# Two adaptively normalised layers with differential, dilated and stick-breaking attention

A Trainium2 kernel in raw Bass, and a series of changes to it. Each change is traced through the code, then its result is given.

The kernel runs two layers over 256 tokens, each as 80 projection steps on TensorE, interleaved with transposes, attention scores and value products at fixed step numbers. The sync engine streams modulation and weight pieces into seven `raw` slots. ScalarE rounds each weight piece into one of eight `w_hi` slots and VectorE subtracts that part from the raw piece into `w_lo`, so that `mm3` can form a product from three matmuls. ScalarE and VectorE also empty the PSUM banks, do the norms, softmax, stick-breaking and gates, and update `xs`, while GpSimd builds the distance biases of maps 8 to 15. All order between engines comes from counted semaphores, whose thresholds are mostly worked out in Python from the step tables.

## The inputs

The reference program's inputs, by name, type and shape:

~~~text
x: float32 [1, 256, 1024]
c: float32 [1, 1024]
norm_w: float32 [2, 1024]
w_mod: float32 [2, 1024, 3072]
b_mod: float32 [2, 3072]
w_in: float32 [2, 1024, 4096]
w_out: float32 [2, 1024, 1024]
a_q_norm: float32 [1, 64]
a_k_norm: float32 [1, 64]
a_lambda: float32 [1, 4, 64]
a_subln: float32 [1, 128]
b_q_norm: float32 [1, 64]
b_k_norm: float32 [1, 64]
c_q_norm: float32 [1, 64]
c_k_norm: float32 [1, 64]
~~~

## The kernel

This version passes the check below. Parts that the changes do not touch are left out, as marked.

~~~python
import math
from contextlib import ExitStack
import concourse.bass as bass
from concourse import mybir
F32 = mybir.dt.float32
F32R = mybir.dt.float32r
BF16 = mybir.dt.bfloat16
ALU = mybir.AluOpType
ACT = mybir.ActivationFunctionType
AX = mybir.AxisListType
P = 128
D = 1024
S = 256
LAYERS = 2
KB = D // P
HD = 64
EPS = 1e-6
SCALE = HD ** -0.5
MASKED = 1e30
LAMBDA_INIT = 0.8 - 0.6 * math.exp(-0.3 * 0)
CH = 512
RAW = 7
PIECES = 8
MAPW = 384
K1, Q1, V1, K2, Q2, V2, G1, G2, O0, O1 = range(10)
W_GROUP = (1, 0, 2, 5, 4, 6, 3, 7)
STEPS = 80
PIECES_OF = 40
def steps_of(layer):
    out = []
    if layer == 0:
        out += [(c, p, s) for p in range(4) for c in (K1, Q1, V1) for s in range(2)]
    else:
        out += [(c, p, s) for s in range(2) for c in (K1, Q1) for p in range(4)]
        out += [(V1, p, s) for p in range(4) for s in range(2)]
    out += [(c, p, s) for c in (K2, Q2, V2, G1, G2) for p in range(4) for s in range(2)]
    out += [(c, p, s) for s in range(2) for ps in ((0, 1), (2, 3)) for c in (O0, O1) for p in ps]
    return out
STEP = [steps_of(layer) for layer in range(LAYERS)]
PIECE = {}
FIRST, LAST = [], []
# ... lines 42 to 48 left out
ORDER = sorted(PIECE, key=PIECE.get)
def done_at(layer, c, side):
    return STEPS * layer + max(g for g, (cc, p, s) in enumerate(STEP[layer]) if (cc, s) == (c, side))
def tiles_done(layer, g):
    return [(c, s) for c in range(10) for s in range(2) if done_at(layer, c, s) == STEPS * layer + g - 1]
def by_columns(layer, c):
    return c in (G1, G2) or layer == 1 and c in (K2, Q2)
def normed(layer, c):
    return c in ((K1, Q1, K2, Q2) if layer == 0 else (K1, Q1))
def hi_at(n):
    if n < 12:
        return FIRST[n] - 6
    return max(FIRST[n] - 8, LAST[n - PIECES] + 1)
def pieces_hi(layer, g):
    return [n for n in range(len(FIRST)) if hi_at(n) == STEPS * layer + g]
def pieces_lo(layer, g):
    return pieces_hi(layer, g - 1) if g else pieces_hi(layer - 1, STEPS - 1) if layer else []
RING = [{K1: 0, Q1: 1, V1: 2, K2: 0, Q2: 1, V2: 0, G1: 1, G2: 0, O0: 1, O1: 2},
        {K1: 0, Q1: 1, V1: 0, K2: 1, Q2: 0, V2: 1, G1: 0, G2: 1, O0: 0, O1: 2}]
def freed_by_scalar(layer, c):
    return c in (V1, V2) or layer == 1 and c in (K2, Q2)
FREED = [[(layer, c, s) for layer in range(LAYERS) for c, s in
          [(c, s) for c in range(8) for s in range(2)] + [(c, s) for s in range(2) for c in (O0, O1)]
          if freed_by_scalar(layer, c) == scalar and not normed(layer, c)] for scalar in range(2)]
def frees(layer, c, side):
    return FREED[freed_by_scalar(layer, c)].index((layer, c, side)) + 1
def before_in_bank(layer, c, side):
    was = [(la, cc) for la, cc, s in ((la, cc, s) for la in range(LAYERS) for cc in range(10) for s in (side,))
           if RING[la][cc] == RING[layer][c] and (la, cc) < (layer, c)]
    return (*was[-1], side) if was else None
TURN_QK = [{K1: (22, 23), Q1: (24, 25), K2: (36, 37), Q2: (43, 44)}, {K1: (15, 16), Q1: (20, 21)}]
PAIRS = 12
PAIR_AT = [27 + 4 * j for j in range(4)] + [46 + 4 * j for j in range(4)] + [STEPS + 23 + 4 * j for j in range(4)]
SUBLN_AT = (52, 53)
STICK_AT, STICK_EVERY = 42, 5
X_SQUARE, X_SEED, X_AT = (70, 72, 78, 80), (73, 81), (74, 83)
FIRST_AT = (-1, -1, 5, 11)
SHIFT, SCALED, GATE = range(3)
FIRST_MODS = [[(0, kind, k) for k in (2 * p, 2 * p + 1) for kind in (SCALED, SHIFT)] for p in range(4)]
LATER_MODS = ([(0, GATE, k) for k in range(KB)] + [(1, kind, k) for kind in (SCALED, SHIFT) for k in range(KB)]
              + [(1, GATE, k) for k in range(KB)])
MOD_AT = [25 + 2 * i for i in range(24)] + [STEPS + 24 + 4 * i for i in range(8)]
GATE_ROWS = (42, STEPS + 56)
H_AT = (0, 6, 12)
NORMS = [(0, K1), (0, Q1), (0, K2), (0, Q2), (0, "subln"), (1, K1), (1, Q1)]
PARTS = [2, 4, 6, 8, 9, 11, 13]
def squared(n, s):
    return n - 5 + 2 * s + 10 if n >= 5 else PARTS[n] if n == 4 else PARTS[n] - 1 + s
def pairs_at(layer, g, lag=0):
    return [j for j in range(PAIRS) if PAIR_AT[j] + lag == STEPS * layer + g]
def group(j):
    return j // 4
def pv_lag(j):
    return 6 if group(j) == 0 else 7
def sticks_at(layer, g, lag=0):
    i, r = divmod(g - lag - STICK_AT, STICK_EVERY)
    return [i] if layer == 1 and r == 0 and 0 <= i < 4 else []
def turned_at(layer, g):
    out = [("qk", layer, c, s) for c, at in TURN_QK[layer].items() for s in range(2) if at[s] == g]
    out += [("subln", i) for i in range(2) if layer == 0 and SUBLN_AT[i] == g]
    out += [("probs", j, 1) for j in pairs_at(layer, g, 4) if group(j) == 0]
    out += [("probs", j, o) for o in range(2) for j in pairs_at(layer, g, 4 + o) if group(j)]
    out += [("x", t) for t in range(2) if X_AT[t] == STEPS * layer + g]
    out += [("first", p) for p in (0, 2) if FIRST_AT[p] == STEPS * layer + g]
    return out
def mixed_at(layer, g):
    at = STEPS * layer + g
    out = [("pair", j) for j in range(PAIRS) if PAIR_AT[j] + pv_lag(j) == at]
    out += [("stick", i) for i in sticks_at(layer, g, 6)]
    out += [("gate", layer, c) for c in range(2) if GATE_ROWS[layer] + c == at]
    out += [("first", p) for p in (1, 3) if FIRST_AT[p] == at]
    out += [("x", t) for t in range(2) if X_AT[t] == at]
    return out
TURNED = [key for layer in range(LAYERS) for g in range(-1 if layer == 0 else 0, STEPS) for key in turned_at(layer, g)]
MIXED = [key for layer in range(LAYERS) for g in range(-1 if layer == 0 else 0, STEPS) for key in mixed_at(layer, g)]
def turned_by_scalar(key):
    return key[0] != "x"
def mixed_by_scalar(key):
    return True
def turned_free(key):
    return sum(turned_by_scalar(k) == turned_by_scalar(key) for k in TURNED[:TURNED.index(key) + 1])
def mixed_free(key):
    return sum(mixed_by_scalar(k) == mixed_by_scalar(key) for k in MIXED[:MIXED.index(key) + 1])
R_C, R_NORM, R_BMOD = 0, KB, KB + LAYERS * KB
R_QK = R_BMOD + LAYERS * 3 * KB
R_SUBLN = R_QK + 6
ROWS = R_SUBLN + 1
C_ID, C_TRI, C_NEG = (P * i for i in range(3))
C_DIST, C_CAUSAL, C_DIL = (P * 3 + S * i for i in range(3))
C_INV = P * 3 + S * 3
CONSTS = C_INV + 16
V_A, V_B, V_NW = 0, 2 * KB, 4 * KB
V_QK = 6 * KB
V_SUBLN = V_QK + 6
V_CACT = V_SUBLN + 1
V_TMP = V_CACT + KB
V_LAM = V_TMP + 8
V_EPS = V_LAM + 8
V_ONE = V_EPS + 1
V_MOD = V_ONE + 1
V_N = V_MOD + LAYERS * 3 * KB
def slope(j, o):
    return 2.0 ** (-2 * (j + 1)) if group(j) == 0 else 2.0 ** (-(2 * (j % 4) + o + 1))
def program(nc, x, w_mod, w, a_lambda, vectors, consts, out):
    with ExitStack() as ctx:
        def sb(name, shape, dt=F32):
            return ctx.enter_context(nc.sbuf_tensor(name, shape, dt))
        def bank(name):
            return ctx.enter_context(nc.psum_tensor(name, [P, 512], F32))
        def sem(name):
            return ctx.enter_context(nc.semaphore(name))
# ... lines 160 to 202 left out
        score = [bank("score0"), bank("score1")]
        turned = bank("turned")
        mixed = bank("mixed")
        def bank_of(layer, c, side):
            return (proj + score)[2 * RING[layer][c] + side]
        raw_full = [sem(f"raw_full{i}") for i in range(RAW)]
        x_in, vec_in, lam_in, cst_in = (sem(n) for n in ("x_in", "vec_in", "lam_in", "cst_in"))
        id_in = sem("id_in")
        cols_T, cols_ok = sem("cols_T"), sem("cols_ok")
        act_c, vec_c = sem("act_c"), sem("vec_c")
        exact_ok, masks_ok = sem("exact_ok"), sem("masks_ok")
        hi_done, lo_done, step_ok = sem("hi_done"), sem("lo_done"), sem("step_ok")
        free_act, free_dve = sem("free_act"), sem("free_dve")
        turn_ok, turn_act, turn_dve = sem("turn_ok"), sem("turn_act"), sem("turn_dve")
        mix_ok, mix_act, mix_dve = sem("mix_ok"), sem("mix_act"), sem("mix_dve")
        mod_done, ab_ok, gate_col = sem("mod_done"), sem("ab_ok"), sem("gate_col")
        c_T, c_ok = sem("c_T"), sem("c_ok")
        x_sq, x_ln, x_seed, x_seed2, x_sum, x_rms, xn_ok = (
            sem(n) for n in ("x_sq", "x_ln", "x_seed", "x_seed2", "x_sum", "x_rms", "xn_ok"))
        h_pre, h_hi_ok, h_ok = sem("h_pre"), sem("h_hi_ok"), sem("h_ok")
        sq_ok, ms_ok, n_ln, n_seed, n_seed2, rn_ok, qn_ok = (
            sem(n) for n in ("sq_ok", "ms_ok", "n_ln", "n_seed", "n_seed2", "rn_ok", "qn_ok"))
        bias_a, bias_ok = sem("bias_a"), sem("bias_ok")
        score_ok, logit_ok, exp_ok, inv_ok, prob_ok = (
            sem(n) for n in ("score_ok", "logit_ok", "exp_ok", "inv_ok", "prob_ok"))
        stick_ok, d_abs, d_exp, d_ln, d_sp, d_hi, sp_ok, d_tri, d_a = (
            sem(n) for n in ("stick_ok", "d_abs", "d_exp", "d_ln", "d_sp", "d_hi", "sp_ok", "d_tri", "d_a"))
        g_abs, g_exp, g_ln, g_sig, g_gate = (sem(n) for n in ("g_abs", "g_exp", "g_ln", "g_sig", "g_gate"))
        y_ok, y_hi_ok, y_lo_ok = sem("y_ok"), sem("y_hi_ok"), sem("y_lo_ok")
        upd, out_ok, stored = sem("upd"), sem("out_ok"), sem("stored")
        dve_step = sem("dve_step")
        mods = [m for group_ in FIRST_MODS for m in group_] + LATER_MODS
        loads = []
        for p in range(4):
            loads += [("mod", m) for m in FIRST_MODS[p]] + [("w", n) for n in range(3 * p, 3 * p + 3)]
        later = [(hi_at(n), 1, ("w", n)) for n in range(12, len(FIRST))]
        later += [(at - 1, 0, ("mod", m)) for at, m in zip(MOD_AT, LATER_MODS)]
        loads += [key for _, _, key in sorted(later)]
        place = {key: i for i, key in enumerate(loads)}
        def raw_tile(key):
            return raw[:, place[key] % RAW, :, :]
        def wait_raw(eng, key):
            eng.wait_ge(raw_full[place[key] % RAW], 16 * (place[key] // RAW + 1))
        def wait_step(eng, at):
            eng.wait_ge(step_ok, at + 1)
        def wait_turned(eng, key):
            eng.wait_ge(turn_ok, TURNED.index(key) + 1)
        def wait_mixed(eng, key):
            eng.wait_ge(mix_ok, MIXED.index(key) + 1)
        block = ctx.enter_context(nc.Block())
        @block.sync
        def _(sp):
            sp.dma_start(rows[:, :], vectors).then_inc(vec_in, 16)
            sp.dma_start(cst[:, C_ID:C_ID + P], consts[:, C_ID:C_ID + P]).then_inc(id_in, 16)
            sp.dma_start(xs[:, :, :], x[0].rearrange("(t p) f -> p t f", p=P)).then_inc(x_in, 16)
            for i, key in enumerate(loads):
                if i >= RAW:
                    was = loads[i - RAW]
                    if was[0] == "mod":
                        sp.wait_ge(mod_done, mods.index(was[1]) + 1)
                    else:
                        sp.wait_ge(lo_done, was[1] + 1)
                whence = w_mod[mods.index(key[1])] if key[0] == "mod" else w[key[1]]
                sp.dma_start(raw_tile(key), whence.rearrange("p (k n) -> p k n", k=2)).then_inc(raw_full[i % RAW], 16)
                if key == ("w", 2):
                    sp.dma_start(lam, a_lambda.rearrange("a i d -> a (i d)").broadcast_to([P, 4 * HD])
                                 .rearrange("p (i d) -> p i d", i=4)).then_inc(lam_in, 16)
                if key == ("w", 11):
                    sp.dma_start(cst[:, C_TRI:], consts[:, C_TRI:]).then_inc(cst_in, 16)
            for i, (t, c) in enumerate((t, c) for t in range(2) for c in range(2)):
                sp.wait_ge(out_ok, i + 1)
                sp.dma_start(out[0, t * P:(t + 1) * P, c * CH:(c + 1) * CH],
                             xs[:, t, c * CH:(c + 1) * CH]).then_inc(stored, 16)
            sp.wait_ge(stored, 64)
        @block.scalar
        def _(act):
            act.preload_act_table_set("natural_log_exp_and_others")
            def rms_seed(ms, y0, t, ln_sem, seed_sem, seed2_sem, n):
                nc.scalar.activation(y0, ms, ACT.Ln, bias=v[:, V_EPS:V_EPS + 1]).then_inc(ln_sem, 1)
                act.wait_ge(ln_sem, n)
                nc.scalar.activation(y0, y0, ACT.Exp, scale=-0.5).then_inc(seed_sem, 1)
                act.wait_ge(seed_sem, n)
                nc.scalar.activation(t, y0, ACT.Square).then_inc(seed2_sem, 1)
            def split_hi(n):
                wait_raw(act, ("w", n))
                if n >= PIECES:
                    wait_step(act, LAST[n - PIECES])
                nc.scalar.activation(w_hi[:, n % PIECES, :, :], raw_tile(("w", n)), ACT.Copy).then_inc(hi_done, 1)
            def h_hi(n, blocks, ts):
                act.wait_ge(h_pre, n - 4)
                nc.scalar.activation(hy_hi[:, blocks, ts], y[:, blocks, ts], ACT.Copy).then_inc(h_hi_ok, 1)
            def square_x(tile, t, cs, junk):
                nc.scalar.activation(junk, xs[:, t, cs], ACT.Square, scale=D ** -0.5,
                                     accum_out=x_ms[:, tile:tile + 1]).then_inc(x_sq, 1)
            def first_blocks(p):
                split_hi(3 * p)
                key, b = ("first", p), (turned, mixed)[p % 2]
                freed = (turn_act, mix_act)[p % 2]
                (wait_turned, wait_mixed)[p % 2](act, key)
                act.wait_ge(ab_ok, p + 1)
                for i in range(2):
                    k = 2 * p + i
                    j = nc.scalar.activation(y[:, k, :], b[:, i * S:(i + 1) * S], ACT.Identity,
                                             scale=v[:, V_A + k:V_A + k + 1], bias=v[:, V_B + k:V_B + k + 1])
                j.then_inc(freed, 1)
                act.wait_ge(freed, (turned_free, mixed_free)[p % 2](key))
                nc.scalar.activation(hy_hi[:, 2 * p:2 * p + 2, :], y[:, 2 * p:2 * p + 2, :], ACT.Copy).then_inc(h_hi_ok, 1)
                for n in range(3 * p + 1, 3 * p + 3):
                    split_hi(n)
            act.wait_ge(cols_ok, 1)
            nc.scalar.activation(v[:, V_CACT:V_CACT + KB], cols[:, R_C:R_C + KB], ACT.Exp, scale=-1.0).then_inc(act_c, 1)
            act.wait_ge(x_in, 16)
            square_x(0, 0, slice(0, D), junk[0])
            act.wait_ge(c_T, 1)
            nc.scalar.activation(c_rows[:, 0:CH], proj[0][:, :], ACT.Copy).then_inc(c_ok, 1)
            act.wait_ge(x_sq, 1)
            act.wait_ge(x_sum, 1)
            rms_seed(x_ms[:, 0:2], x_y[:, 0:2], x_t[:, 0:2], x_ln, x_seed, x_seed2, 1)
            act.wait_ge(c_T, 2)
            nc.scalar.activation(c_rows[:, CH:], proj[1][:, :], ACT.Copy).then_inc(c_ok, 1)
            act.wait_ge(x_rms, 1)
            nc.scalar.activation(xn[:, 0, :], xs[:, 0, :], ACT.Copy, scale=x_t[:, 0:1]).then_inc(xn_ok, 1)
            first_blocks(0)
            act.wait_ge(vec_c, 2)
            nc.scalar.activation(v[:, V_LAM + 2:V_LAM + 4], v[:, V_LAM:V_LAM + 2], ACT.Exp).then_inc(act_c, 1)
            def take_turned(key):
                wait_turned(act, key)
                if key[0] == "qk":
# ... lines 331 to 334 left out
                    nc.scalar.activation(to[:, grp, :, s * P:(s + 1) * P],
                                         turned[:, :].rearrange("p (a s) -> p a s", a=4), ACT.Copy,
                                         scale=v[:, w_col:w_col + 1]).then_inc(turn_act, 1)
                elif key[0] == "subln":
                    i = key[1]
                    nc.scalar.activation(y[:, 2 * i:2 * i + 2, :], turned[:, :].rearrange("p (a s) -> p a s", a=2),
                                         ACT.Copy, scale=v[:, V_SUBLN:V_SUBLN + 1]).then_inc(turn_act, 1)
                elif key[0] == "probs":
                    _, j, o = key
                    if j >= 2:
                        wait_mixed(act, ("pair", j - 2))
                    nc.scalar.activation(probsT[:, (2 * j + o) % 4, :], turned[:, 0:MAPW], ACT.Copy).then_inc(turn_act, 1)
            def take_mixed(key):
                if key[0] == "gate":
                    c = key[2]
                    wait_mixed(act, key)
                    nc.scalar.activation(gate[:, c * CH:(c + 1) * CH], mixed[:, :], ACT.Copy).then_inc(mix_act, 1)
                elif key[0] == "pair":
                    j = key[1]
# ... lines 354 to 359 left out
                    else:
                        blk = j if group(j) == 1 else j - 8
                        nc.scalar.activation(y[:, blk, :], mixed[:, 0:S], ACT.Copy).then_inc(mix_act, 1)
                elif key[0] == "stick":
                    wait_mixed(act, key)
                    nc.scalar.activation(y[:, 4 + key[1], :], mixed[:, 0:S], ACT.Copy).then_inc(mix_act, 1)
            def exp_map(j, o):
                M = 2 * j + o
# ... lines 368 to 376 left out
            def scale_map(j, o):
                M = 2 * j + o
                act.wait_ge(inv_ok, M - 7)
                for tile, cs in enumerate((slice(0, P), slice(P, MAPW))):
                    i = nc.scalar.activation(probs[:, M % 4, cs], probs[:, M % 4, cs], ACT.Copy,
                                             scale=stat[:, M % 4, 4 + tile:5 + tile])
                i.then_inc(prob_ok, 1)
            def norm_seed(n, width):
                act.wait_ge(ms_ok, squared(n, 1))
                if n >= 2:
                    act.wait_ge(qn_ok, PARTS[n - 2])
                rms_seed(n_ms[:, n % 2, 0:width], n_y[:, n % 2, 0:width], n_t[:, n % 2, 0:width],
                         n_ln, n_seed, n_seed2, n + 1)
            def take_tile(layer, c, s):
                b = bank_of(layer, c, s)
                wait_step(act, done_at(layer, c, s))
                if c in (V1, V2):
                    nc.scalar.activation(val[:, int(c == V2), s, :], b[:, :], ACT.Copy).then_inc(free_act, 1)
                elif normed(layer, c):
                    n = NORMS.index((layer, c))
                    if n:
                        act.wait_ge(ms_ok, squared(n - 1, s))
                    if n == 5:
                        act.wait_ge(upd, 4)
                    nc.scalar.activation(sq[:, s, :], b[:, :], ACT.Square, scale=HD ** -0.5).then_inc(sq_ok, 1)
                elif c in (K2, Q2):
                    to, f = (kT, 1.0) if c == K2 else (qT, SCALE)
                    nc.scalar.activation(to[:, 1, 2 * s:2 * s + 2, :], b[:, :].rearrange("p (a s) -> p a s", a=2),
                                         ACT.Copy, scale=f).then_inc(free_act, 1)
                elif c in (G1, G2):
                    n = 4 * layer + 2 * (c - G1) + s
                    g = gt[:, s, :]
                    if n >= 2:
                        act.wait_ge(y_ok, n - 1)
                    nc.scalar.activation(g, b[:, :], ACT.Abs).then_inc(g_abs, 1)
                    act.wait_ge(g_abs, n + 1)
                    nc.scalar.activation(g, g, ACT.Exp, scale=-1.0).then_inc(g_exp, 1)
                    act.wait_ge(g_exp, n + 1)
                    nc.scalar.activation(g, g, ACT.Ln, bias=1.0).then_inc(g_ln, 1)
            for layer in range(LAYERS):
                for g in range(STEPS):
# ... lines 418 to 430 left out
                    for t in range(2):
# ... lines 432 to 435 left out
                        if at == X_AT[t] + 1:
# ... lines 437 to 444 left out
                            act.wait_ge(turn_dve, turned_free(("x", t)))
                            nc.scalar.activation(hy_hi[:, 0:4, ts], y[:, 0:4, ts], ACT.Copy).then_inc(h_hi_ok, 1)
                            act.wait_ge(mix_act, mixed_free(("x", t)))
                            nc.scalar.activation(hy_hi[:, 4:8, ts], y[:, 4:8, ts], ACT.Copy).then_inc(h_hi_ok, 1)
                    for j in pairs_at(layer, g, 1):
                        exp_map(j, 0)
# ... lines 451 to 461 left out
                    for i in sticks_at(layer, g, 1):
# ... lines 463 to 467 left out
                        act.wait_ge(d_abs, 2 * i + 2)
                        nc.scalar.activation(logits[:, :, :], logits[:, :, :], ACT.Exp, scale=-1.0).then_inc(d_exp, 1)
                        act.wait_ge(d_exp, i + 1)
                        nc.scalar.activation(logits[:, :, :], logits[:, :, :], ACT.Ln, bias=1.0).then_inc(d_ln, 1)
                    for i in sticks_at(layer, g, 3):
# ... lines 473 to 475 left out
                        slots = slice(2 * (i % 2), 2 * (i % 2) + 2)
                        nc.scalar.activation(sp_hi[:, :, :], probs[:, slots, :], ACT.Copy).then_inc(d_hi, 1)
                    for c, s in tiles_done(layer, g):
                        if c < O0:
                            take_tile(layer, c, s)
                    for n, (la, c) in enumerate(NORMS):
                        if c != "subln" and done_at(la, c, 1) + 2 == at:
                            norm_seed(n, 16)
                        if c == "subln" and at == SUBLN_AT[0] - 5:
                            act.wait_ge(mix_act, mixed_free(("pair", 3)))
                            act.wait_ge(ms_ok, PARTS[3])
                            nc.scalar.activation(sq[:, :, :], gt[:, :, :], ACT.Square, scale=P ** -0.5).then_inc(sq_ok, 1)
                        if c == "subln" and at == SUBLN_AT[0] - 4:
                            norm_seed(n, 8)
                    for c in (G1, G2):
                        for s in range(2):
# ... lines 492 to 495 left out
                            if done_at(layer, c, s) + 3 == at:
# ... lines 497 to 500 left out
                                to = 8 + blk if c == G1 else blk
                                nc.scalar.activation(hy_hi[:, to:to + 2, :], y[:, blk:blk + 2, :], ACT.Copy).then_inc(y_hi_ok, 1)
                    if at == 20:
                        act.wait_ge(cst_in, 16)
                        nc.scalar.activation(exact[:, :, :], cst[:, C_TRI:C_NEG + P].rearrange("p (a b) -> p a b", a=2),
                                             ACT.Copy).then_inc(exact_ok, 1)
                    for n in pieces_hi(layer, g):
                        if n >= 12:
                            split_hi(n)
        @block.vector
        def _(dve):
            steps = [0]
            def link(ins):
                steps[0] += 1
                ins.then_inc(dve_step, 1)
                dve.wait_ge(dve_step, steps[0])
            def col(i, n=1):
                return v[:, i:i + n]
            def split_lo(n):
                dve.wait_ge(hi_done, n + 1)
                nc.vector.tensor_tensor(w_lo[:, n % PIECES, :, :], raw_tile(("w", n)),
                                        w_hi[:, n % PIECES, :, :], ALU.subtract).then_inc(lo_done, 1)
            def refine(ms, y0, t, link_last=True):
                link(nc.vector.scalar_tensor_tensor(out=t, in0=ms, scalar=EPS, in1=t, op0=ALU.add, op1=ALU.mult))
                return nc.vector.scalar_tensor_tensor(out=t, in0=t, scalar=-3.0, in1=y0, op0=ALU.add, op1=ALU.mult)
# ... lines 526 to 535 left out
            def take_scale(layer, k, n):
                b, o, m = R_BMOD + 3 * KB * layer + k, KB * layer + k, V_MOD + 3 * KB * layer + k
                dve.wait_ge(mod_done, 2 * (k + 2) if layer == 0 else 16 + 24)
                nc.vector.tensor_tensor(col(V_B + o, n), col(m, n), cols[:, b:b + n], ALU.add)
                link(nc.vector.tensor_tensor(col(V_TMP, n), col(m + KB, n), cols[:, b + KB:b + KB + n], ALU.add))
                nc.vector.scalar_tensor_tensor(out=col(V_A + o, n), in0=col(V_TMP, n), scalar=1.0,
                                               in1=col(V_NW + o, n), op0=ALU.add, op1=ALU.mult).then_inc(ab_ok, 1)
            def take_gate(layer):
                b, m = R_BMOD + 3 * KB * layer + 2 * KB, V_MOD + 3 * KB * layer + 2 * KB
                dve.wait_ge(mod_done, 16 + (8 if layer == 0 else 32))
                nc.vector.tensor_tensor(col(m, KB), col(m, KB), cols[:, b:b + KB], ALU.add).then_inc(gate_col, 1)
            def first_blocks(p):
                for m in FIRST_MODS[p]:
                    take_mod(m)
                take_scale(0, 2 * p, 2)
                split_lo(3 * p)
                h_lo(p + 1, slice(2 * p, 2 * p + 2), slice(0, S))
                for n in range(3 * p + 1, 3 * p + 3):
                    split_lo(n)
            def h_lo(n, blocks, ts):
                dve.wait_ge(h_hi_ok, n)
                nc.vector.tensor_tensor(hy_lo[:, blocks, ts], y[:, blocks, ts], hy_hi[:, blocks, ts],
                                        ALU.subtract).then_inc(h_ok, 1)
# ... lines 559 to 573 left out
            nc.vector.tensor_tensor_reduce(out=junk[1], in0=xs[:, 1, :], in1=xs[:, 1, :], scale=1.0 / D, scalar=0.0,
                                           op0=ALU.mult, op1=ALU.add, accum_out=x_ms[:, 1:2]).then_inc(x_sum, 1)
            dve.wait_ge(x_seed2, 1)
            refine(x_ms[:, 0:2], x_y[:, 0:2], x_t[:, 0:2]).then_inc(x_rms, 1)
# ... lines 578 to 588 left out
            def logits_of(j, o):
                M = 2 * j + o
# ... lines 591 to 605 left out
            def normalise(j, o):
                M = 2 * j + o
# ... lines 608 to 617 left out
                    link(nc.vector.scalar_tensor_tensor(out=st[:, 6:8], in0=st[:, 4:6], scalar=col(V_LAM + 4),
                                                        in1=stat[:, (M - 1) % 4, 2:4], op0=ALU.mult, op1=ALU.mult))
                for tile, cs in enumerate((slice(0, P), slice(P, MAPW))):
                    if group(j) == 0:
                        i = nc.vector.scalar_tensor_tensor(
                            out=probs[:, M % 4, cs], in0=probs[:, M % 4, cs], scalar=st[:, 6 + tile:7 + tile],
                            in1=probs[:, (M - 1) % 4, cs], op0=ALU.mult, op1=ALU.add)
                    else:
                        i = nc.vector.tensor_scalar_mul(probs[:, M % 4, cs], probs[:, M % 4, cs],
                                                        st[:, 4 + tile:5 + tile])
                i.then_inc(prob_ok, 1)
            def sum_squares(n, s, heads, width):
                dve.wait_ge(sq_ok, squared(n, s))
                src = sq[:, :, :].rearrange("p a b -> p (a b)") if width == P else sq[:, s, :]
                if n >= 2:
                    dve.wait_ge(n_seed2, n - 1)
                nc.vector.reduce_sum(n_ms[:, n % 2, heads * s:heads * s + heads],
                                     src.rearrange("p (h d) -> p h d", h=heads), axis=AX.X).then_inc(ms_ok, 1)
            def norm_scale(n, width, of=None):
                dve.wait_ge(n_seed2, n + 1)
                t = n_t[:, n % 2, 0:width]
                link(refine(n_ms[:, n % 2, 0:width], n_y[:, n % 2, 0:width], t))
                if of is not None:
                    for s in range(2):
                        i = nc.vector.tensor_tensor(t[:, 8 * s:8 * s + 8], t[:, 8 * s:8 * s + 8], of, ALU.mult)
                    link(i)
                return t
            def norm_tiles(n):
# ... lines 646 to 650 left out
                for s in range(2):
                    if n:
                        was = NORMS[n - 1] if n != 5 else NORMS[3]
                        wait_turned(dve, ("qk", *was, s))
                    nc.vector.tensor_tensor(qn[:, s, :].rearrange("p (h d) -> p h d", h=8),
                                            bank_of(layer, c, s)[:, :].rearrange("p (h d) -> p h d", h=8),
# ... lines 657 to 682 left out
            def update_x(layer, c, s):
                half, wide = c - O0, slice(CH * (c - O0), CH * (c - O0) + CH)
                wait_step(dve, done_at(layer, c, s))
                nc.vector.tensor_tensor(sq[:, half, :], bank_of(layer, c, s)[:, :], gate[:, wide],
                                        ALU.mult).then_inc(free_dve, 1)
                dve.wait_ge(free_dve, frees(layer, c, s))
                nc.vector.tensor_tensor(xs[:, s, wide], xs[:, s, wide], sq[:, half, :],
                                        ALU.add).then_inc(upd if layer == 0 else out_ok, 1)
            for layer in range(LAYERS):
                for g in range(STEPS + layer):
# ... lines 693 to 740 left out
                    for i in sticks_at(layer, g, 2):
# ... lines 742 to 746 left out
                        for o in range(2):
                            nc.vector.scalar_tensor_tensor(
                                out=probs[:, (2 * i + o) % 4, :], in0=score[o][:, 0:MAPW], scalar=0.0,
                                in1=logits[:, o, :], op0=ALU.max, op1=ALU.add).then_inc(d_sp, 1)
                    for c in (G1, G2):
                        for s in range(2):
                            for lag in (2, 3, 4):
                                if done_at(layer, c, s) + lag == at:
                                    gate_tile(layer, c, s, lag)
                    if at == 44:
                        nc.vector.tensor_scalar_mul(mask_id[:, :], ident, MASKED)
                        nc.vector.tensor_copy(mask_tri[:, :], tri).then_inc(masks_ok, 1)
                    for n in pieces_lo(layer, g):
                        if n >= 12:
                            split_lo(n)
                    for i, m in enumerate(LATER_MODS):
                        if MOD_AT[i] == at:
                            take_mod(m)
                            if m == (0, GATE, KB - 1) or m == (1, GATE, KB - 1):
                                take_gate(m[0])
                            if m == (1, SHIFT, KB - 1):
                                take_scale(1, 0, KB)
                    for t in range(2):
                        if at == X_SQUARE[2 * t + 1]:
                            dve.wait_ge(x_sq, 2 * t + 3)
                            nc.vector.tensor_tensor(x_ms[:, 2 * t:2 * t + 1], x_ms[:, 2 * t:2 * t + 1],
                                                    x_ms[:, 2 * t + 1:2 * t + 2], ALU.add).then_inc(x_sum, 1)
                        if at == X_SEED[t]:
                            dve.wait_ge(x_seed2, 2 + t)
                            dve.wait_ge(x_sum, 2 + t)
                            link(refine(x_ms[:, 2 * t:2 * t + 1], x_y[:, t:t + 1], x_t[:, t:t + 1]))
                            nc.vector.tensor_scalar_mul(xn[:, t, :], xs[:, t, :], x_t[:, t:t + 1]).then_inc(xn_ok, 1)
        @block.gpsimd
        def _(pool):
            pool.wait_ge(cst_in, 16)
            wait_turned(pool, ("qk", 0, Q2, 1))
            for M in range(8, 16):
                if M >= 12:
                    pool.wait_ge(logit_ok, M - 3)
                b = bias[:, M % 4, :]
                nc.gpsimd.tensor_scalar(b, dist, slope(M // 2, M % 2), 0.0, ALU.mult, ALU.add).then_inc(bias_a, 1)
                pool.wait_ge(bias_a, M - 7)
                nc.gpsimd.tensor_tensor(b, b, dilated, ALU.add).then_inc(bias_ok, 1)
        @block.tensor
        def _(pe):
            def mm(o, a, b, start, stop):
                return nc.tensor.matmul(o, a, b, start=start, stop=stop, skip_group_check=True)
            def mm3(o, a_hi, a_lo, b_hi, b_lo, start, stop):
                mm(o, a_hi, b_hi, start, False)
                mm(o, a_hi, b_lo, False, False)
                return mm(o, a_lo, b_hi, False, stop)
            def turned_left(key):
                i = TURNED.index(key)
                if i:
                    was = TURNED[i - 1]
                    pe.wait_ge(turn_act if turned_by_scalar(was) else turn_dve, turned_free(was))
            def mixed_left(key):
                i = MIXED.index(key)
                if i:
                    was = MIXED[i - 1]
                    pe.wait_ge(mix_act if mixed_by_scalar(was) else mix_dve, mixed_free(was))
            def turn_norm(layer, c, s):
                key = ("qk", layer, c, s)
                pe.wait_ge(qn_ok, PARTS[NORMS.index((layer, c))] - 1 + s)
                turned_left(key)
                for b in range(4):
                    i = nc.tensor.transpose(turned[:, b * P:(b + 1) * P], qn[:, s, b * P:(b + 1) * P], ident)
                i.then_inc(turn_ok, 1)
            def turn_subln(i):
                pe.wait_ge(qn_ok, PARTS[4])
                turned_left(("subln", i))
                for h in range(2):
                    for t in range(2):
                        b = 2 * h + t
                        s = nc.tensor.transpose(turned[:, b * P:(b + 1) * P], y_tok[:, 2 * i + h, t, :], ident)
                s.then_inc(turn_ok, 1)
            def turn_probs(j, o):
                pe.wait_ge(prob_ok, 2 * j + o + 1)
                turned_left(("probs", j, o))
                for b in range(3):
                    i = nc.tensor.transpose(turned[:, b * P:(b + 1) * P], probs[:, (2 * j + o) % 4, b * P:(b + 1) * P], ident)
                i.then_inc(turn_ok, 1)
            def turn_x(t):
                pe.wait_ge(xn_ok, 3 + t)
                turned_left(("x", t))
                for k in range(4):
                    i = nc.tensor.transpose(turned[:, k * P:(k + 1) * P], xn[:, t, k * P:(k + 1) * P], ident)
                i.then_inc(turn_ok, 1)
            def mix_x(t):
                mixed_left(("x", t))
                for k in range(4):
                    i = nc.tensor.transpose(mixed[:, k * P:(k + 1) * P], xn[:, t, (4 + k) * P:(5 + k) * P], ident)
                i.then_inc(mix_ok, 1)
            def two_heads(grp, blk, slots):
                pair = [(mixed[HD * o:HD * o + HD, :], slice(HD * (2 * blk + o), HD * (2 * blk + o + 1)), probsT[:, slots[o], :])
                        for o in range(2)]
                for o, f, pT in pair:
                    mm(o[:, 0:S], val[:, grp, 0, f], pT[:, 0:S], True, False)
                for o, f, pT in pair:
                    i = mm(o[:, P:S], val[:, grp, 1, f], pT[:, S:MAPW], False, True)
                i.then_inc(mix_ok, 1)
# ... lines 848 to 863 left out
            def mix_sticks(i):
                pe.wait_ge(d_a, 2 * i + 2)
                if i == 0:
                    pe.wait_ge(free_act, frees(1, V2, 1))
                mixed_left(("stick", i))
                two_heads(1, i, [(2 * i + o) % 4 for o in range(2)])
            def gate_rows(layer, c):
                key = ("gate", layer, c)
                pe.wait_ge(gate_col, layer + 1)
                mixed_left(key)
                for i in range(4):
                    m = V_MOD + 3 * KB * layer + 2 * KB + 4 * c + i
                    j = mm(mixed[:, i * P:(i + 1) * P], v[:, m:m + 1].broadcast_to([P, P]), ident, i == 0, True)
                j.then_inc(mix_ok, 1)
            def first_turn(p):
                key, b = ("first", p), (turned, mixed)[p % 2]
                if FIRST_AT[p] >= 0:
                    (turned_left, mixed_left)[p % 2](key)
                for a in range(2):
                    for t in range(2):
                        s = nc.tensor.transpose(b[:, a * S + t * P:a * S + (t + 1) * P],
                                                xn[:, t, (2 * p + a) * P:(2 * p + a + 1) * P], ident)
                s.then_inc((turn_ok, mix_ok)[p % 2], 1)
# ... lines 887 to 919 left out
            def stick_sums(i):
                pe.wait_ge(sp_ok, i + 1)
                pe.wait_ge(exact_ok, 1)
                for o in range(2):
                    b = score[o]
                    for part in (sp_hi[:, o, :], sp_lo[:, o, :]):
                        mm(b[:, 0:MAPW], tri_r, part, False, False)
                        s = mm(b[:, P:S], neg_r, part[:, S:MAPW], False, part is sp_lo[:, o, :])
                s.then_inc(d_tri, 1)
            def project(layer, g):
                at = STEPS * layer + g
                c, p, s = STEP[layer][g]
                n = PIECE[layer, c, p]
                wh, wl = w_hi[:, n % PIECES, :, :], w_lo[:, n % PIECES, :, :]
                if layer == 0 and c == K1 and s == 0:
                    pe.wait_ge(h_ok, p + 1)
                if layer == 1 and c == K1 and p in (0, 2):
                    pe.wait_ge(h_ok, 5 + 2 * s + p // 2)
                if c >= O0:
                    pe.wait_ge(y_lo_ok, 4 * layer + p + 1)
                if at == FIRST[n]:
                    pe.wait_ge(lo_done, n + 1)
                if p == 0:
                    was = before_in_bank(layer, c, s)
                    if was:
                        freed = free_act if freed_by_scalar(was[0], was[1]) else free_dve
                        if normed(*was[:2]):
                            pe.wait_ge(qn_ok, PARTS[NORMS.index(was[:2])] - 1 + s)
                        else:
                            pe.wait_ge(freed, frees(*was))
                    if c == O1:
                        if layer == 0:
                            pe.wait_ge(logit_ok, 16)
                        else:
# ... lines 954 to 1025 left out
def small_vectors(inputs):
    import numpy as np
    rows = [np.reshape(inputs[name], (-1, P)) for name in ("c", "norm_w", "b_mod")]
    rows += [np.concatenate([inputs[f"{g}_{qk}_norm"]] * 2, axis=1) for g in "abc" for qk in "qk"]
    rows += [inputs["a_subln"]]
    used = np.concatenate(rows, axis=0)
    return np.concatenate([used, np.zeros((P - len(used), P), used.dtype)], axis=0)
def tiles_of(a):
    import numpy as np
    return np.ascontiguousarray(a.reshape(4, 2, P, CH).transpose(0, 2, 1, 3)).reshape(4, P, 2 * CH)
def mod_tiles(w_mod):
    import numpy as np
    order = [m for group_ in FIRST_MODS for m in group_] + LATER_MODS
    return np.stack([np.ascontiguousarray(w_mod[layer][:, D * kind + P * k:D * kind + P * (k + 1)].T)
                     for layer, kind, k in order])
def weight_tiles(w_in, w_out):
    import numpy as np
    chunks = {}
    for layer in range(LAYERS):
        for c in range(10):
            w, col = (w_in[layer], CH * W_GROUP[c]) if c < O0 else (w_out[layer], CH * (c - O0))
            chunks[layer, c] = tiles_of(w[:, col:col + CH])
    return np.stack([chunks[layer, c][p] for layer, c, p in ORDER])
def kernel(**inputs):
# ... lines 1050 to 1058 left out
    args = [nc.dram_tensor(name, a.shape, mybir.dt.from_np(a.dtype), kind="ExternalInput").ap()
            for name, a in arrays.items()]
    out = nc.dram_tensor("out_x", (1, S, D), F32, kind="ExternalOutput").ap()
# ... lines 1062 to 1064 left out
~~~

## The check

Each version is built for the chip and then run in the instruction-level simulator with its race detector on. The run must end, and the outputs must be finite and agree with the reference within bounds. A version can fail by a data race (a PSUM bank conflict among them), a semaphore race, a deadlock, NaN or inf, wrong values, a read of memory that it has not written, or a refusal by the build. The simulator fills memory that was never written with NaN and refuses most reads of bytes that still belong to an earlier tile.

## Change 1, to the kernel above

This one passes the check and is taken as given; a later change starts from it.

~~~diff
--- before.py
+++ after.py
@@ -63,6 +63,10 @@
     return [n for n in range(len(FIRST)) if hi_at(n) == STEPS * layer + g]
 def pieces_lo(layer, g):
     return pieces_hi(layer, g - 1) if g else pieces_hi(layer - 1, STEPS - 1) if layer else []
+def by_dma(n):
+    return 12 <= n < 36 and n % 2 == 0
+def lows(n):
+    return sum(by_dma(i) == by_dma(n) for i in range(n + 1))
 RING = [{K1: 0, Q1: 1, V1: 2, K2: 0, Q2: 1, V2: 0, G1: 1, G2: 0, O0: 1, O1: 2},
         {K1: 0, Q1: 1, V1: 0, K2: 1, Q2: 0, V2: 1, G1: 0, G2: 1, O0: 0, O1: 2}]
 def freed_by_scalar(layer, c):
@@ -212,6 +216,7 @@
         act_c, vec_c = sem("act_c"), sem("vec_c")
         exact_ok, masks_ok = sem("exact_ok"), sem("masks_ok")
         hi_done, lo_done, step_ok = sem("hi_done"), sem("lo_done"), sem("step_ok")
+        neg_ok, lo_dma = sem("neg_ok"), sem("lo_dma")
         free_act, free_dve = sem("free_act"), sem("free_dve")
         turn_ok, turn_act, turn_dve = sem("turn_ok"), sem("turn_act"), sem("turn_dve")
         mix_ok, mix_act, mix_dve = sem("mix_ok"), sem("mix_act"), sem("mix_dve")
@@ -243,6 +248,8 @@
             return raw[:, place[key] % RAW, :, :]
         def wait_raw(eng, key):
             eng.wait_ge(raw_full[place[key] % RAW], 16 * (place[key] // RAW + 1))
+        def wait_lo(eng, n):
+            eng.wait_ge(lo_dma if by_dma(n) else lo_done, lows(n) * (16 if by_dma(n) else 1))
         def wait_step(eng, at):
             eng.wait_ge(step_ok, at + 1)
         def wait_turned(eng, key):
~~~

## Change 2, on top of change 1

~~~diff
--- before.py
+++ after.py
@@ -216,7 +216,7 @@
         act_c, vec_c = sem("act_c"), sem("vec_c")
         exact_ok, masks_ok = sem("exact_ok"), sem("masks_ok")
         hi_done, lo_done, step_ok = sem("hi_done"), sem("lo_done"), sem("step_ok")
-        neg_ok, lo_dma = sem("neg_ok"), sem("lo_dma")
+        neg_ok, lo_dma = sem("neg_ok"), [sem(f"lo_dma{i}") for i in range(PIECES)]
         free_act, free_dve = sem("free_act"), sem("free_dve")
         turn_ok, turn_act, turn_dve = sem("turn_ok"), sem("turn_act"), sem("turn_dve")
         mix_ok, mix_act, mix_dve = sem("mix_ok"), sem("mix_act"), sem("mix_dve")
@@ -249,7 +249,10 @@
         def wait_raw(eng, key):
             eng.wait_ge(raw_full[place[key] % RAW], 16 * (place[key] // RAW + 1))
         def wait_lo(eng, n):
-            eng.wait_ge(lo_dma if by_dma(n) else lo_done, lows(n) * (16 if by_dma(n) else 1))
+            if by_dma(n):
+                eng.wait_ge(lo_dma[n % PIECES], 16 * sum(by_dma(i) for i in range(n % PIECES, n + 1, PIECES)))
+            else:
+                eng.wait_ge(lo_done, lows(n))
         def wait_step(eng, at):
             eng.wait_ge(step_ok, at + 1)
         def wait_turned(eng, key):
@@ -268,7 +271,7 @@
                     if was[0] == "mod":
                         sp.wait_ge(mod_done, mods.index(was[1]) + 1)
                     else:
-                        sp.wait_ge(lo_done, was[1] + 1)
+                        wait_lo(sp, was[1])
                 whence = w_mod[mods.index(key[1])] if key[0] == "mod" else w[key[1]]
                 sp.dma_start(raw_tile(key), whence.rearrange("p (k n) -> p k n", k=2)).then_inc(raw_full[i % RAW], 16)
                 if key == ("w", 2):
@@ -295,6 +298,9 @@
                 if n >= PIECES:
                     wait_step(act, LAST[n - PIECES])
                 nc.scalar.activation(w_hi[:, n % PIECES, :, :], raw_tile(("w", n)), ACT.Copy).then_inc(hi_done, 1)
+                if by_dma(n):
+                    nc.scalar.activation(w_lo[:, n % PIECES, :, :], raw_tile(("w", n)), ACT.Copy,
+                                         scale=-1.0).then_inc(neg_ok, 1)
             def h_hi(n, blocks, ts):
                 act.wait_ge(h_pre, n - 4)
                 nc.scalar.activation(hy_hi[:, blocks, ts], y[:, blocks, ts], ACT.Copy).then_inc(h_hi_ok, 1)
@@ -764,7 +770,7 @@
                         nc.vector.tensor_scalar_mul(mask_id[:, :], ident, MASKED)
                         nc.vector.tensor_copy(mask_tri[:, :], tri).then_inc(masks_ok, 1)
                     for n in pieces_lo(layer, g):
-                        if n >= 12:
+                        if n >= 12 and not by_dma(n):
                             split_lo(n)
                     for i, m in enumerate(LATER_MODS):
                         if MOD_AT[i] == at:
@@ -785,15 +791,29 @@
                             nc.vector.tensor_scalar_mul(xn[:, t, :], xs[:, t, :], x_t[:, t:t + 1]).then_inc(xn_ok, 1)
         @block.gpsimd
         def _(pool):
+            def add_raw(n):
+                pool.wait_ge(neg_ok, lows(n))
+                nc.gpsimd.dma_start(w_lo[:, n % PIECES, :, :].bitcast(F32), raw_tile(("w", n)),
+                                    accum_op=ALU.add).then_inc(lo_dma[n % PIECES], 16)
             pool.wait_ge(cst_in, 16)
+            pieces = [n for n in range(PIECES_OF) if by_dma(n)]
+            for n in pieces:
+                if FIRST[n] <= 46:
+                    add_raw(n)
             wait_turned(pool, ("qk", 0, Q2, 1))
             for M in range(8, 16):
+                for n in pieces:
+                    if 46 < FIRST[n] and FIRST[n] // 2 - 24 == M - 8:
+                        add_raw(n)
                 if M >= 12:
                     pool.wait_ge(logit_ok, M - 3)
                 b = bias[:, M % 4, :]
                 nc.gpsimd.tensor_scalar(b, dist, slope(M // 2, M % 2), 0.0, ALU.mult, ALU.add).then_inc(bias_a, 1)
                 pool.wait_ge(bias_a, M - 7)
                 nc.gpsimd.tensor_tensor(b, b, dilated, ALU.add).then_inc(bias_ok, 1)
+            for n in pieces:
+                if FIRST[n] >= 64:
+                    add_raw(n)
         @block.tensor
         def _(pe):
             def mm(o, a, b, start, stop):
@@ -945,7 +965,7 @@
                 if c >= O0:
                     pe.wait_ge(y_lo_ok, 4 * layer + p + 1)
                 if at == FIRST[n]:
-                    pe.wait_ge(lo_done, n + 1)
+                    wait_lo(pe, n)
                 if p == 0:
                     was = before_in_bank(layer, c, s)
                     if was:
~~~

The change has twelve pieces' `w_lo` made by a negated ScalarE copy and an accumulating GpSimd DMA of the raw tile, tracked by `lo_dma` per slot. Two things are to be checked: whether each `add_raw` starts after its `w_lo` copy and ends before matmuls read `w_lo` or loads refill `raw`, and whether GpSimd's order of `add_raw` and bias work lets every wait be met.

`split_hi` writes `w_hi`, then the negated `w_lo` copy that raises `neg_ok`, both behind `wait_raw` and `wait_step(act, LAST[n - PIECES])`. `add_raw(n)` waits for `neg_ok` at `lows(n)`, 1 to 12 over pieces 12, 14 to 34, and adds 16 to `lo_dma[n % PIECES]`. The Trainium skill's DMA page says that only the full 16 means landed data. Slot 4 serves pieces 12, 20 and 28 at 16, 32 and 48; piece 20's copy follows piece 12's last step, so two adds never share a count. `wait_lo` holds both the first matmul and the refill. VectorE's count stays dense: `lows(13)` is 13.

GpSimd adds pieces 12 to 22 first, on copies of ScalarE steps 16 to 36, before the turn at step 44. Pieces 24 to 30 come at `M` 8, 10, 12 and 14, on copies of steps 40 to 52, ahead of pairs at 46 to 58. Pieces 32 and 34 follow `logit_ok` 12, that is map 11, whose probabilities are turned at step 55; their first uses are 64 and 66. No circle closes.

Verdict: it passes the check.

Result: the version passed the check.

## Change 3, on top of change 2

~~~diff
--- before.py
+++ after.py
@@ -965,7 +965,7 @@
                 if c >= O0:
                     pe.wait_ge(y_lo_ok, 4 * layer + p + 1)
                 if at == FIRST[n]:
-                    wait_lo(pe, n)
+                    pe.wait_ge(lo_done, n + 1)
                 if p == 0:
                     was = before_in_bank(layer, c, s)
                     if was:
~~~

The change makes TensorE wait, at a piece's first use in `project`, for `lo_done` to reach `n + 1` in place of calling `wait_lo`. Two things are to be checked: whether a `by_dma` piece's accumulating DMA into `w_lo` is complete before the matmuls read it, and whether `lo_done` receives enough increments to reach `n + 1` at each such step.

Piece 12 is the first that `by_dma` selects. Its `w_lo` slot 4 gets a negated ScalarE copy and then the DMA of `add_raw(12)`, which reports on `lo_dma[4]` alone. At step 24, `FIRST[12]`, TensorE now waits for `lo_done` at 13. VectorE skips piece 12, so pieces 0 to 11 give 12 increments and `split_lo(13)` gives the thirteenth. `split_lo(13)` waits for `hi_done` at 14 and for nothing from GpSimd. TensorE can therefore pass with `lo_dma[4]` still at 0, and `mm3` reads `wl` while the accumulating DMA is writing it. A matmul that reads before the add uses the negated weight in place of the small remainder.

The counts fail as well. Two layers of ten chunks and four pieces make 80 pieces; 12 go by DMA, so `lo_done` ends at 68, while the last piece asks for 80. That wait could never be met, but it stands in layer 1. The wait for 13 is supplied, so the unordered read of `w_lo` at step 24 comes first.

Verdict: it fails with a data race.

Result: the version failed with a data race.

~~~text
RaceCondition: Single-core race (core 0)
READ(w_lo) without proper synchronization with prior op WRITE(w_lo) that updates lo_dma4 to 16, but this READ only waited on lo_dma4 >= 0. The prior op is SDMA packets on SWDGE queue 0 (qPoolDynamic) engines 0,1,2,3,4,5,6,7,8,9,10,11,12,13,14,15 (#0 on engine 0).
Prior Instruction I-1962 :  PL DMACopy wait:S[neg_ok]>=1 out=[dt.float32@w_lo_set+4096:[[8192, 128], [1, 1024]]] in=[dt.float32@raw_set:[[7168, 128], [1, 1024]]] queue=qPoolDynamic mode=Copy oob_is_err=True cce_op=AluOpType.add single_packet=False ant_dge_precooked=False  update:S[lo_dma4]+=16
[cut]
~~~

## Change 4, to the kernel above

~~~diff
--- before.py
+++ after.py
@@ -395,7 +395,7 @@
                 elif normed(layer, c):
                     n = NORMS.index((layer, c))
                     if n:
-                        act.wait_ge(ms_ok, squared(n - 1, s))
+                        act.wait_ge(ms_ok, 9 if n == 5 else PARTS[n - 1] - 1 + s)
                     if n == 5:
                         act.wait_ge(upd, 4)
                     nc.scalar.activation(sq[:, s, :], b[:, :], ACT.Square, scale=HD ** -0.5).then_inc(sq_ok, 1)
~~~

The change replaces the `ms_ok` threshold that ScalarE awaits before squaring a normed tile into `sq`, using `PARTS` and a literal 9 in place of `squared`. Two things are to be checked: whether the thresholds for layer 0 and for `n == 5` equal the former ones, and whether ScalarE overwrites `sq[:, 1, :]` for layer 1's `Q1` only after the reduction for `K1` side 1 has read it.

`take_tile` reaches this wait for `n` 1, 2, 3, 5 and 6; index 4 is `"subln"`. For 1 to 3, `squared(n - 1, s)` is `PARTS[n - 1] - 1 + s`, the new expression. For `n == 5`, `squared(4, s)` is `PARTS[4]`, which is 9, the literal. These thresholds are equal. For `n` 6, layer 1's `Q1`, the former values are 10 and 12 and the new ones 10 and 11, so only side 1 is lowered.

Layer 1's steps run `K1` side 1 at 88 to 91 and `Q1` side 1 at 92 to 95. `tiles_done` therefore has ScalarE square `Q1` side 1 in its step 96. In step 93, `done_at(1, K1, 1) + 2`, ScalarE runs `norm_seed(5, 16)`, which opens with `act.wait_ge(ms_ok, squared(n, 1))`, and `squared(5, 1)` is 12. ScalarE has thus already waited for the former threshold, three steps earlier in its own stream, when it overwrites `sq[:, 1, :]`. The lowered wait asks for nothing that this one does not cover, and the read of `K1` side 1 stays protected.

Verdict: it passes the check.

Result: the version passed the check.
